# Start-up of the first projection: the low split of weight tile 0's first quarter moves from VectorE to GpSimd, and TensorE's idle filler becomes wide matmuls

A Trainium2 kernel in raw Bass, reviewed for correctness before it was run.

## The reference

~~~python
import jax, jax.numpy as jnp
from jax import lax
import numpy as np
D_MODEL = 1024
BATCH = 1
SEQ = 256
DEPTH = 2
N_HEADS = 8
N_KV_HEADS = 2
HEAD_DIM = 64
ATTN_WIDTH = N_HEADS * HEAD_DIM
KV_WIDTH = N_KV_HEADS * HEAD_DIM
WINDOW = 128
ROT_DIM = HEAD_DIM // 4
ROPE_THETA = 500000.0
HGRN_HEADS = 4
HGRN_HEAD_DIM = 128
HGRN_WIDTH = HGRN_HEADS * HGRN_HEAD_DIM
CHUNK = 64
NORM_EPS = 1e-6
MASK_VALUE = -1e30
SPLITS = (ATTN_WIDTH, KV_WIDTH, KV_WIDTH, ATTN_WIDTH,
          HGRN_WIDTH, HGRN_WIDTH, HGRN_WIDTH, HGRN_WIDTH,
          D_MODEL, D_MODEL)
IN_WIDTH = 2 * ATTN_WIDTH + 2 * KV_WIDTH + 4 * HGRN_WIDTH + 2 * D_MODEL
def rms_norm(x, w):
    xf = x.astype(jnp.float32)
    y = xf * lax.rsqrt(jnp.mean(xf * xf, axis=-1, keepdims=True) + NORM_EPS)
    return (y * w.astype(jnp.float32)).astype(x.dtype)
def partial_rope(x, positions):
    half = ROT_DIM // 2
    inv_freq = jnp.power(ROPE_THETA, -jnp.arange(half, dtype=jnp.float32) * (2.0 / ROT_DIM))
    ang = positions.astype(jnp.float32)[..., None] * inv_freq
    cos = jnp.cos(ang)[:, :, None, :]
    sin = jnp.sin(ang)[:, :, None, :]
    xr = x[..., :ROT_DIM].astype(jnp.float32)
    x1, x2 = xr[..., :half], xr[..., half:]
    rot = jnp.concatenate([x1 * cos - x2 * sin, x2 * cos + x1 * sin], axis=-1)
    return jnp.concatenate([rot.astype(x.dtype), x[..., ROT_DIM:]], axis=-1)
def sliding_window_attention(q, k, v, sinks):
    B, T = q.shape[0], q.shape[1]
    nb = T // WINDOW
    G = N_HEADS // N_KV_HEADS
    qb = q.astype(jnp.float32).reshape(B, nb, WINDOW, N_KV_HEADS, G, HEAD_DIM) * (HEAD_DIM ** -0.5)
    def band(a):
        a = a.astype(jnp.float32).reshape(B, nb, WINDOW, N_KV_HEADS, HEAD_DIM)
        prev = jnp.pad(a[:, :-1], ((0, 0), (1, 0), (0, 0), (0, 0), (0, 0)))
        return jnp.concatenate([prev, a], axis=2)
    kb, vb = band(k), band(v)
    blk = jnp.arange(nb)[:, None]
    qpos = blk * WINDOW + jnp.arange(WINDOW)[None, :]
    kpos = (blk - 1) * WINDOW + jnp.arange(2 * WINDOW)[None, :]
    delta = qpos[:, :, None] - kpos[:, None, :]
    mask = (delta >= 0) & (delta < WINDOW) & (kpos[:, None, :] >= 0)
    s = jnp.einsum('bnqhgd,bnkhd->bhgnqk', qb, kb)
    s = jnp.where(mask, s, MASK_VALUE)
    sink = sinks.astype(jnp.float32).reshape(N_KV_HEADS, G)[None, :, :, None, None, None]
    m = jnp.maximum(jnp.max(s, axis=-1, keepdims=True), sink)
    p = jnp.exp(s - m)
    p = p / (jnp.sum(p, axis=-1, keepdims=True) + jnp.exp(sink - m))
    o = jnp.einsum('bhgnqk,bnkhd->bnqhgd', p, vb)
    return o.reshape(B, T, ATTN_WIDTH)
def hgrn2_recurrence(q, k, v, logf):
    B, T, H, Dk = q.shape
    Dv = v.shape[-1]
    n = T // CHUNK
    def chunks(a):
        return a.reshape(B, n, CHUNK, H, a.shape[-1]).transpose(1, 0, 3, 2, 4)
    causal = jnp.tril(jnp.ones((CHUNK, CHUNK), dtype=bool))[:, :, None]
    def step(S, blk):
        qc, kc, vc, gc = blk
        G = jnp.cumsum(gc, axis=-2)
        diff = G[:, :, :, None, :] - G[:, :, None, :, :]
        decay = jnp.exp(jnp.where(causal, diff, MASK_VALUE))
        scores = jnp.einsum('bhtd,bhsd,bhtsd->bhts', qc, kc, decay)
        o = (jnp.einsum('bhts,bhsv->bhtv', scores, vc)
             + jnp.einsum('bhtd,bhdv->bhtv', qc * jnp.exp(G), S))
        G_end = G[:, :, -1:, :]
        S = (S * jnp.exp(G_end)[:, :, 0, :, None]
             + jnp.einsum('bhsd,bhsv->bhdv', kc * jnp.exp(G_end - G), vc))
        return S, o
    S0 = jnp.zeros((B, H, Dk, Dv), jnp.float32)
    _, o = lax.scan(step, S0, (chunks(q), chunks(k), chunks(v), chunks(logf)))
    return o.transpose(1, 0, 3, 2, 4).reshape(B, T, H, Dv)
def first_inputs(seed: int = 0) -> dict:
    key = jax.random.key(seed)
    ks = jax.random.split(key, 12)
    f32 = jnp.float32
    x = jax.random.normal(ks[0], (BATCH, SEQ, D_MODEL), f32)
    offsets = jax.random.randint(ks[1], (BATCH, 1), 0, 1024, dtype=jnp.int32)
    positions = (jnp.arange(SEQ, dtype=jnp.int32)[None, :] + offsets).astype(jnp.int32)
    norm_w = 1.0 + 0.02 * jax.random.normal(ks[2], (DEPTH, D_MODEL), f32)
    w_in = jax.random.normal(ks[3], (DEPTH, D_MODEL, IN_WIDTH), f32) * D_MODEL ** -0.5
    attn_sinks = 0.5 * jax.random.normal(ks[4], (DEPTH, N_HEADS), f32)
    hgrn_norm_w = 1.0 + 0.02 * jax.random.normal(ks[5], (DEPTH, HGRN_HEAD_DIM), f32)
    w_up_attn = jax.random.normal(ks[6], (DEPTH, ATTN_WIDTH, D_MODEL), f32) * ATTN_WIDTH ** -0.5
    w_up_hgrn = jax.random.normal(ks[7], (DEPTH, HGRN_WIDTH, D_MODEL), f32) * HGRN_WIDTH ** -0.5
    w_out = jax.random.normal(ks[8], (DEPTH, D_MODEL, D_MODEL), f32) * D_MODEL ** -0.5
    lb_logits = 0.1 * jax.random.normal(ks[9], (DEPTH, HGRN_WIDTH), f32)
    final_norm_w = 1.0 + 0.02 * jax.random.normal(ks[10], (D_MODEL,), f32)
    return {'x': x, 'positions': positions, 'norm_w': norm_w, 'w_in': w_in,
            'attn_sinks': attn_sinks, 'hgrn_norm_w': hgrn_norm_w, 'w_up_attn': w_up_attn,
            'w_up_hgrn': w_up_hgrn, 'w_out': w_out, 'lb_logits': lb_logits,
            'final_norm_w': final_norm_w}
def first_block(x, positions, norm_w, w_in, attn_sinks, hgrn_norm_w, w_up_attn, w_up_hgrn,
              w_out, lb_logits, final_norm_w):
    B, T, _ = x.shape
    split_points = [int(s) for s in np.cumsum(SPLITS)[:-1]]
    lb_soft = jax.nn.softmax(lb_logits.astype(jnp.float32), axis=0)
    lb_all = jnp.cumsum(lb_soft, axis=0) - lb_soft[0]
    for layer in range(DEPTH):
        h = rms_norm(x, norm_w[layer])
        proj = h @ w_in[layer]
        (q, k, v, z_attn, q_h, f_h, i_h, g_h, gate_attn, gate_hgrn) = jnp.split(proj, split_points, axis=-1)
        q = partial_rope(q.reshape(B, T, N_HEADS, HEAD_DIM), positions)
        k = partial_rope(k.reshape(B, T, N_KV_HEADS, HEAD_DIM), positions)
        v = v.reshape(B, T, N_KV_HEADS, HEAD_DIM)
        a = sliding_window_attention(q, k, v, attn_sinks[layer]).astype(x.dtype) * jax.nn.silu(z_attn)
        lb = lb_all[layer]
        fx = f_h.astype(jnp.float32)
        logf = jnp.log(lb + (1.0 - lb) * jax.nn.sigmoid(fx))
        kin = (1.0 - lb) * jax.nn.sigmoid(-fx)
        qin = jax.nn.silu(q_h.astype(jnp.float32))
        heads = lambda t: t.reshape(B, T, HGRN_HEADS, HGRN_HEAD_DIM)
        o = hgrn2_recurrence(heads(qin), heads(kin), heads(i_h.astype(jnp.float32)), heads(logf))
        o = o * lax.rsqrt(jnp.mean(o * o, axis=-1, keepdims=True) + NORM_EPS) * hgrn_norm_w[layer].astype(jnp.float32)
        b = o.reshape(B, T, HGRN_WIDTH).astype(x.dtype) * jax.nn.silu(g_h)
        merged = (jax.nn.sigmoid(gate_attn) * (a @ w_up_attn[layer])
                  + jax.nn.sigmoid(gate_hgrn) * (b @ w_up_hgrn[layer]))
        x = x + merged @ w_out[layer]
    return rms_norm(x, final_norm_w)
DEPTH_2 = 1
N_ATT_HEADS = 8
ATT_WIDTH = N_ATT_HEADS * HEAD_DIM
Q_BLOCK = 128
CONV_WIDTH = 512
CONV_K = 3
N_GROUPS = 4
EXPERTS_PER_GROUP = 4
N_EXPERTS = N_GROUPS * EXPERTS_PER_GROUP
TOP_K_IN_GROUP = 2
D_EXPERT = 256
PLE_DIM = 256
EPS = 1e-6
NEG_INF = -1e30
PROJ_SIZES = (ATT_WIDTH, ATT_WIDTH, ATT_WIDTH, N_ATT_HEADS,
              CONV_WIDTH, CONV_WIDTH, CONV_WIDTH, D_MODEL, D_MODEL)
PROJ_WIDTH = 3 * ATT_WIDTH + N_ATT_HEADS + 3 * CONV_WIDTH + 2 * D_MODEL
def rms_norm_2(x, g):
    xf = x.astype(jnp.float32)
    y = xf * lax.rsqrt(jnp.mean(xf * xf, axis=-1, keepdims=True) + EPS)
    return (y * g.astype(jnp.float32)).astype(x.dtype)
def split_offsets():
    offs, acc = [], 0
    for s in PROJ_SIZES[:-1]:
        acc += s
        offs.append(acc)
    return offs
def forgetting_attention(q, k, v, log_f):
    b, s, h, d = q.shape
    n_blocks = s // Q_BLOCK
    c = jnp.cumsum(log_f, axis=1).transpose(0, 2, 1)
    qh = q.transpose(0, 2, 1, 3)
    kh = k.transpose(0, 2, 1, 3)
    vh = v.transpose(0, 2, 1, 3)
    q_blocks = jnp.moveaxis(qh.reshape(b, h, n_blocks, Q_BLOCK, d), 2, 0)
    c_blocks = jnp.moveaxis(c.reshape(b, h, n_blocks, Q_BLOCK), 2, 0)
    key_pos = jnp.arange(s)
    scale = HEAD_DIM ** -0.5
    def one_block(args):
        qb, cqb, blk = args
        q_pos = blk * Q_BLOCK + jnp.arange(Q_BLOCK)
        logits = jnp.einsum('bhqd,bhkd->bhqk', qb, kh).astype(jnp.float32) * scale
        logits = logits + (cqb[..., :, None] - c[..., None, :])
        causal = key_pos[None, :] <= q_pos[:, None]
        logits = jnp.where(causal, logits, NEG_INF)
        probs = jax.nn.softmax(logits, axis=-1)
        return jnp.einsum('bhqk,bhkd->bhqd', probs.astype(vh.dtype), vh)
    out = lax.map(one_block, (q_blocks, c_blocks, jnp.arange(n_blocks)))
    out = out.transpose(1, 0, 3, 2, 4).reshape(b, s, h * d)
    return out
def causal_short_conv(u, w):
    s = u.shape[1]
    u_pad = jnp.pad(u, ((0, 0), (CONV_K - 1, 0), (0, 0)))
    y = w[0] * u_pad[:, 0:s]
    for j in range(1, CONV_K):
        y = y + w[j] * u_pad[:, j:j + s]
    return y
def hierarchical_moe(h, w_rg, b_rg, w_re, b_re, w_gate, w_up, w_down):
    b, s, d = h.shape
    ht = h.reshape(b * s, d)
    g_logits = (ht @ w_rg + b_rg).astype(jnp.float32)
    g_prob = jax.nn.softmax(g_logits, axis=-1)
    g_val, g_idx = lax.top_k(g_prob, 1)
    e_logits = (ht @ w_re + b_re).astype(jnp.float32)
    e_logits = e_logits.reshape(-1, N_GROUPS, EXPERTS_PER_GROUP)
    e_in = jnp.take_along_axis(e_logits, g_idx[:, :, None], axis=1)[:, 0]
    e_prob = jax.nn.softmax(e_in, axis=-1)
    e_val, e_idx = lax.top_k(e_prob, TOP_K_IN_GROUP)
    e_val = e_val / jnp.sum(e_val, axis=-1, keepdims=True)
    gate = g_val * e_val
    global_idx = g_idx * EXPERTS_PER_GROUP + e_idx
    combine = jnp.sum(jax.nn.one_hot(global_idx, N_EXPERTS, dtype=jnp.float32)
                      * gate[..., None], axis=1)
    a = jnp.einsum('td,edf->tef', ht, w_gate)
    u = jnp.einsum('td,edf->tef', ht, w_up)
    hid = jax.nn.silu(a) * u * combine[..., None].astype(ht.dtype)
    out = jnp.einsum('tef,efd->td', hid, w_down)
    return out.reshape(b, s, d)
def second_inputs(seed: int = 0) -> dict:
    key = jax.random.key(seed)
    ks = jax.random.split(key, 24)
    L, D = DEPTH_2, D_MODEL
    f32 = jnp.float32
    def nrm(k, shape, scale):
        return jax.random.normal(k, shape, f32) * scale
    def gain(k, shape):
        return 1.0 + 0.05 * jax.random.normal(k, shape, f32)
    return {
        "x": nrm(ks[0], (BATCH, SEQ, D), 1.0),
        "p": nrm(ks[1], (DEPTH_2, BATCH, SEQ, PLE_DIM), 1.0),
        "attn_norm_g": gain(ks[2], (L, D)),
        "w_in": nrm(ks[3], (L, D, PROJ_WIDTH), D ** -0.5),
        "b_f": 1.0 + 3.0 * jax.random.uniform(ks[4], (L, N_ATT_HEADS), f32),
        "q_norm_g": gain(ks[5], (L, HEAD_DIM)),
        "k_norm_g": gain(ks[6], (L, HEAD_DIM)),
        "conv_w": nrm(ks[7], (L, CONV_K, CONV_WIDTH), CONV_K ** -0.5),
        "w_out_att": nrm(ks[8], (L, ATT_WIDTH, D), ATT_WIDTH ** -0.5),
        "w_out_conv": nrm(ks[9], (L, CONV_WIDTH, D), CONV_WIDTH ** -0.5),
        "w_o": nrm(ks[10], (L, D, D), D ** -0.5),
        "ffn_norm_g": gain(ks[11], (L, D)),
        "w_rg": nrm(ks[12], (L, D, N_GROUPS), D ** -0.5),
        "b_rg": nrm(ks[13], (L, N_GROUPS), 0.01),
        "w_re": nrm(ks[14], (L, D, N_EXPERTS), D ** -0.5),
        "b_re": nrm(ks[15], (L, N_EXPERTS), 0.01),
        "w_gate": nrm(ks[16], (L, N_EXPERTS, D, D_EXPERT), D ** -0.5),
        "w_up": nrm(ks[17], (L, N_EXPERTS, D, D_EXPERT), D ** -0.5),
        "w_down": nrm(ks[18], (L, N_EXPERTS, D_EXPERT, D), D_EXPERT ** -0.5),
        "ple_norm_g": gain(ks[19], (L, D)),
        "w_pg": nrm(ks[20], (L, D, D), D ** -0.5),
        "w_ple": nrm(ks[21], (L, PLE_DIM, D), PLE_DIM ** -0.5),
    }
def second_block(x, p, attn_norm_g, w_in, b_f, q_norm_g, k_norm_g, conv_w, w_out_att,
              w_out_conv, w_o, ffn_norm_g, w_rg, b_rg, w_re, b_re, w_gate, w_up, w_down,
              ple_norm_g, w_pg, w_ple):
    b, s, _ = x.shape
    offs = split_offsets()
    for i in range(DEPTH_2):
        h = rms_norm_2(x, attn_norm_g[i])
        proj = h @ w_in[i]
        q, k, v, f_logit, cb, cc, cu, ga, gb = jnp.split(proj, offs, axis=-1)
        q = rms_norm_2(q.reshape(b, s, N_ATT_HEADS, HEAD_DIM), q_norm_g[i])
        k = rms_norm_2(k.reshape(b, s, N_ATT_HEADS, HEAD_DIM), k_norm_g[i])
        v = v.reshape(b, s, N_ATT_HEADS, HEAD_DIM)
        log_f = jax.nn.log_sigmoid(f_logit.astype(jnp.float32) + b_f[i].astype(jnp.float32))
        y_att = forgetting_attention(q, k, v, log_f)
        y_conv = cb * causal_short_conv(cc * cu, conv_w[i])
        merged = (jax.nn.sigmoid(ga) * (y_att @ w_out_att[i])
                  + jax.nn.sigmoid(gb) * (y_conv @ w_out_conv[i]))
        x = x + merged @ w_o[i]
        h2 = rms_norm_2(x, ffn_norm_g[i])
        x = x + hierarchical_moe(h2, w_rg[i], b_rg[i], w_re[i], b_re[i],
                                 w_gate[i], w_up[i], w_down[i])
        h3 = rms_norm_2(x, ple_norm_g[i])
        x = x + jax.nn.sigmoid(h3 @ w_pg[i]) * (p[i] @ w_ple[i])
    return x
def setup_inputs(seed=0):
    out = dict(first_inputs(seed))
    for name, value in second_inputs(seed + 1).items():
        if name != "x":
            out[name + "_2"] = value
    return out
def reference(
    x, positions, norm_w, w_in, attn_sinks, hgrn_norm_w, w_up_attn, w_up_hgrn, w_out, lb_logits,
    final_norm_w, p_2, attn_norm_g_2, w_in_2, b_f_2, q_norm_g_2, k_norm_g_2, conv_w_2,
    w_out_att_2, w_out_conv_2, w_o_2, ffn_norm_g_2, w_rg_2, b_rg_2, w_re_2, b_re_2, w_gate_2,
    w_up_2, w_down_2, ple_norm_g_2, w_pg_2, w_ple_2,
):
    x = first_block(
        x, positions, norm_w, w_in, attn_sinks, hgrn_norm_w, w_up_attn, w_up_hgrn, w_out,
        lb_logits, final_norm_w,
    )
    return second_block(
        x, p_2, attn_norm_g_2, w_in_2, b_f_2, q_norm_g_2, k_norm_g_2, conv_w_2, w_out_att_2,
        w_out_conv_2, w_o_2, ffn_norm_g_2, w_rg_2, b_rg_2, w_re_2, b_re_2, w_gate_2, w_up_2,
        w_down_2, ple_norm_g_2, w_pg_2, w_ple_2,
    )
_drawn_inputs = setup_inputs
def setup_inputs(seed=0):
    import zlib
    import numpy as np
    out = dict(_drawn_inputs(seed))
    spreads = {}
    factors = {'attn_sinks': 8.0,
     'lb_logits': 6.515,
     'q_norm_g_2': 3.968,
     'k_norm_g_2': 4.785,
     'b_rg_2': 3.176,
     'b_re_2': 21.435,
     'ple_norm_g_2': 6.364}
    for name, (base, spread) in spreads.items():
        noise = np.random.default_rng([zlib.crc32(name.encode()), seed]).standard_normal(out[name].shape)
        drawn = base * np.exp(spread * noise) if base else spread * noise
        out[name] = __import__('jax').numpy.asarray(drawn.astype(out[name].dtype))
    for name, factor in factors.items():
        out[name] = (out[name] * factor).astype(out[name].dtype)
    return out
~~~

## The kernel before

This version passed the check below.

Parts that the change does not touch are left out, as marked.

~~~python
from contextlib import ExitStack
import numpy as np
import concourse.bass as bass
from concourse import mybir
F32 = mybir.dt.float32
F32R = mybir.dt.float32r
I32 = mybir.dt.int32
U8 = mybir.dt.uint8
U32 = mybir.dt.uint32
ALU = mybir.AluOpType
ACT = mybir.ActivationFunctionType
AX = mybir.AxisListType.X
P = 128
TT = 2
D = 1024
HEAD = 64
KT = D // P
W = 512
RING = 3
EPS = 1e-6
MASKED = -1e30
LEVELS = ["quad", 3, 4, 5, 6, 7, 8]
GATE_FLOOR = -43.0
N_MASKS = len(LEVELS) - 3
# ... lines 25 to 44 left out
TM = T2 + NT2
EXPERTS = 16
STEPS = 16
# ... lines 48 to 54 left out
EXPERT_TILES = step_tiles()
AT_TILE = {key: TM + 1 + i for i, key in enumerate(EXPERT_TILES)}
TG = TM + 1 + len(EXPERT_TILES)
WHOLE_TILES = [AT_TILE["up%d" % part, s] for s in range(3, STEPS - 1, 4) for part in range(2)]
WINDOWS = [(0, 1), (0,), (1,), (1,)]
LAST_PIECES = [(0, 0, W), (1, 0, W // 2), (1, W // 2, W)]
OUT_PIECES = [(tt, 0, W) for tt in range(TT)] + [(tt, W + a, W + b) for tt, a, b in LAST_PIECES]
# ... lines 62 to 106 left out
COLS = ["norm_w", "attn_norm", "final_norm", "lb", "hgrn", "ffn_norm", "ple_norm", "conv", "q_gain", "k_gain"]
COL_COUNT = dict(norm_w=2 * KT, attn_norm=KT, final_norm=KT, lb=2 * 4, hgrn=2, ffn_norm=KT,
# ... lines 109 to 113 left out
N_COLS = _n
LAYER_COLS = 4 + 4 + 1 + 8
def build(nc, A, out):
    ctx = ExitStack()
    with ctx:
        def sb(name, shape, dt=F32):
            return ctx.enter_context(nc.sbuf_tensor("sb_" + name, shape, dt))
        def sem(name):
            return ctx.enter_context(nc.semaphore(name))
        raw = sb("raw", [P, RING, 2048])
        w_hi = sb("w_hi", [P, RING, 2048], F32R)
        w_lo = sb("w_lo", [P, RING, 2048], F32R)
        x = sb("x", [P, TT, D])
        xm = sb("xm", [P, TT * D])
# ... lines 128 to 153 left out
        arena_end = nc.sbuf_base
        ident = sb("ident", [P, P])
        amask = sb("amask", [P, 4, P])
        lmask = sb("lmask", [P, N_MASKS, 32], U8)
# ... lines 158 to 215 left out
        E = [xm[:, 0:1024], xm[:, 1024:2048]]
# ... lines 217 to 245 left out
        pl, pg = pl_t, pg_t
        raws = [raw[:, i, :] for i in range(RING)] + [raw3[:, :]]
        his = [w_hi[:, i, :] for i in range(RING)] + [w_hi3[:, :]]
        los = [w_lo[:, i, :] for i in range(RING)] + [w_lo3[:, :]]
        xT = raw3[:, :].rearrange("p (k t) -> p k t", k=KT)
        x_hi, x_lo = (t[:, :].rearrange("p (t k q) -> p t k q", t=TT, k=KT) for t in (w_hi3, w_lo3))
# ... lines 252 to 279 left out
        mm = [ctx.enter_context(nc.psum_tensor(f"mm{i}", [P, 1024], F32)) for i in range(2)]
        aux = [ctx.enter_context(nc.psum_tensor(f"aux{i}", [P, 1024], F32)) for i in range(2)]
# ... lines 282 to 296 left out
        names = ("ident_ready", "iota_ready", "amask_ready", "cols_ready", "setup_pe", "lb_in", "lb_exp",
# ... lines 298 to 309 left out
                 "scatter_ready", "y_half", "tail_T_ready", "pg_half",
                 "pg_ready", "final_ready", "out_done", "selneg_ready", "tri_ready", "setup_chain", "angle_chain", "level_seen", "load_begun", "first_loaded0", "first_loaded1", "quarter_hi", "quarter_lo", "half_loaded0", "half_loaded1", "first_quarter", "x_half_T", "half_hi", "half_lo",
                 "dve_chain", "act_chain", "pool_chain")
        S = {n: sem(n) for n in names}
# ... lines 314 to 421 left out
            sp.wait_ge(S["out_done"], 16 * len(OUT_PIECES))
        @block.gpsimd
        def _(pool):
            angle_count = [0]
            def step(ins):
                angle_count[0] += 1
                ins.then_inc(S["angle_chain"], 1)
                pool.wait_ge(S["angle_chain"], angle_count[0])
            def rope_angles():
                inv_freq = [float(np.float32(np.power(np.float32(500000.0), np.float32(-i * (2.0 / 16))))) for i in range(8)]
                pool.wait_ge(in_pos, 16)
                step(pool.tensor_copy(st[:, 56:58], pos_i[:]))
                for i in range(8):
                    ins = pool.tensor_scalar(rope_t[:, 0, :, i], st[:, 56:58], inv_freq[i], None, ALU.mult)
                step(ins)
                step(pool.tensor_scalar(rope_t[:, 1], rope_t[:, 0], 1.0 / (2 * np.pi), None, ALU.mult))
                step(pool.tensor_scalar(rope_t[:, 1], rope_t[:, 1], 12582912.0, None, ALU.add))
                step(pool.tensor_scalar(rope_t[:, 1], rope_t[:, 1], 12582912.0, None, ALU.subtract))
                part1 = 6.28125
                part2 = 2029.0 / 2 ** 20
                part3 = 2 * np.pi - part1 - part2
                for c in (part1, part2, part3):
                    step(pool.tensor_scalar(rope_t[:, 2], rope_t[:, 1], c, None, ALU.mult))
                    step(pool.tensor_tensor(rope_t[:, 0], rope_t[:, 0], rope_t[:, 2], ALU.subtract))
                step(pool.tensor_scalar(rope_t[:, 4], rope_t[:, 0], np.pi / 2, None, ALU.add))
                step(pool.tensor_scalar(rope_t[:, 3], rope_t[:, 4], float(np.pi), 2 * np.pi, ALU.is_gt, ALU.mult))
                step(pool.tensor_tensor(rope_t[:, 4], rope_t[:, 4], rope_t[:, 3], ALU.subtract))
                step(pool.tensor_copy(rope_t[:, 5], rope_t[:, 0]))
                top = 3.1415925
                pool.tensor_scalar(rope_t[:, 4:6], rope_t[:, 4:6], top, -top, ALU.min, ALU.max).then_inc(S["rope_in"], 1)
            pool.memset(ident[:], 0.0).then_inc(S["pool_chain"], 1)
            pool.wait_ge(S["pool_chain"], 1)
            pool.affine_select(out=ident[:], in_=ident[:], compare_op=ALU.not_equal, fill=1.0, base=0,
                               pattern=[[-1, P]], channel_multiplier=1).then_inc(S["ident_ready"], 1)
            pool.iota(iota_t, pattern=[[1, P]], base=0, channel_multiplier=0).then_inc(S["iota_ready"], 1)
            pool.iota(iota_s, pattern=[[0, N_MASKS]], base=0, channel_multiplier=1).then_inc(S["iota_ready"], 1)
            load_rows(pool, rows[1:], in_rows)
            for b in range(4):
                i = pool.memset(amask[:, b, :], 0.0)
            i.then_inc(S["pool_chain"], 1)
            pool.wait_ge(S["pool_chain"], 2)
            pool.affine_select(out=amask[:, 0, :], in_=amask[:, 0, :], compare_op=ALU.is_gt, fill=MASKED, base=0,
                               pattern=[[1, P]], channel_multiplier=-1)
            for b in (1, 3):
                i = pool.affine_select(out=amask[:, b, :], in_=amask[:, b, :], compare_op=ALU.is_ge, fill=MASKED,
                                       base=0, pattern=[[-1, P]], channel_multiplier=1)
            i.then_inc(S["amask_ready"], 1)
            pool.wait_ge(in_x[1], 16)
            pool.dma_start(lcols_all[:, :, LAYER_COLS - 8:], A["attn_sinks"].partition_broadcast(P)).then_inc(in_sinks, 16)
            pool.dma_start(pos_i[:].unsqueeze(2), A["positions"].rearrange("(t p one) -> p t one", p=P, one=1),
                           allow_slow_non_contiguous=True).then_inc(in_pos, 16)
            rope_angles()
            pool.dma_start(ffn_gain[:], A["ffn_norm_g_2"].rearrange("(p k) -> p k", k=KT)).then_inc(S["ffn_gain_in"], 16)
            pool.wait_ge(S["pT_ready"], 6)
            pool.memset(wf_hi[:].bitcast(F32), 0.0)
            pool.memset(wf_lo[:].bitcast(F32), 0.0).then_inc(S["wf_zero"], 1)
            pool.wait_ge(S["b_ready"], 2)
            pool.memset(selneg, 0.0).then_inc(S["pool_chain"], 1)
            pool.memset(tri, 1.0).then_inc(S["pool_chain"], 1)
            pool.wait_ge(S["pool_chain"], 4)
            sel3 = selneg.rearrange("h (g c) -> h g c", g=8)
            pool.affine_select(out=sel3, in_=sel3, compare_op=ALU.not_equal, fill=-1.0, base=0,
                               pattern=[[-1, 8], [0, P]], channel_multiplier=1).then_inc(S["pool_chain"], 1)
            pool.wait_ge(S["pool_chain"], 5)
            pool.affine_select(out=sel3, in_=sel3, compare_op=ALU.not_equal, fill=-1.0, base=-64,
                               pattern=[[-1, 8], [0, P]], channel_multiplier=1).then_inc(S["selneg_ready"], 1)
            pool.affine_select(out=tri[:, 0:P], in_=tri[:, 0:P], compare_op=ALU.is_ge, fill=0.0, base=0,
                               pattern=[[1, P]], channel_multiplier=-1).then_inc(S["tri_ready"], 1)
            pool.wait_ge(S["aT_lo_ready"], 5)
            pool.iota(counted[:, 0:256], pattern=[[1, 256]], base=1, channel_multiplier=0).then_inc(S["iota_done"], 1)
            pool.iota(counted[:, 256:258], pattern=[[P, 2]], base=1, channel_multiplier=1).then_inc(S["iota_done"], 1)
            def of_x(t, tt):
                return t[:, tt, :, 64:128].rearrange("p k q -> p q k")
            def late_low(tt):
                return pool.tensor_tensor(of_x(x_lo, tt), x[:, tt, W:2 * W].rearrange("p (q k) -> p q k", k=KT),
# ... lines 497 to 504 left out
                               ).then_inc(S["quarter_ready"], 1)
        @block.tensor
        def _(pe):
            pe.sem_inc(tile_done, RING)
            for p in range(2):
                pe.sem_inc(mm_free[p], 1)
                pe.sem_inc(aux_free[p], 1)
            def products(dst, lhs, k, tt, rhs, start, stop):
                a_hi = lhs[0][:, k, tt * P:(tt + 1) * P]
                a_lo = lhs[1][:, k, tt * P:(tt + 1) * P]
                pe.matmul(dst, a_hi, rhs[0], start=start, stop=False, skip_group_check=True)
                pe.matmul(dst, a_hi, rhs[1], start=False, stop=False, skip_group_check=True)
                return pe.matmul(dst, a_lo, rhs[0], start=False, stop=stop, skip_group_check=True)
            def tile_parts(t, n, width=2048):
                return [w[slot(t)][:, 0:width].rearrange("p (k n) -> p k n", n=n) for w in (his, los)]
            def use_tile(t, sofar, body, n, width=2048, first_half=None):
                if first_half is None:
                    pe.wait_ge(lo_split, sofar + (RING + 1))
                body(tile_parts(t, n, width)).then_inc(tile_done, 1)
            def products_T(dst, w, k, c, acts, start, stop):
                cs = slice(c * P, (c + 1) * P)
                pe.matmul(dst, w[0][:, k, cs], acts[0][:, k, :], start=start, stop=False, skip_group_check=True)
                pe.matmul(dst, w[0][:, k, cs], acts[1][:, k, :], start=False, stop=False, skip_group_check=True)
                return pe.matmul(dst, w[1][:, k, cs], acts[0][:, k, :], start=False, stop=stop, skip_group_check=True)
            def first_products(dst, w, acts, acts_wait, first_half):
                for k in range(2):
                    if first_half == 1 and k == 0:
                        pe.wait_ge(S["first_quarter"], 1)
                    else:
                        pe.wait_ge(S["half_hi"], first_half)
                    acts_wait(k)
                    for c in range(4):
                        cs = slice(c * P, (c + 1) * P)
                        for a in range(2):
                            pe.matmul(dst[:, c * 256:(c + 1) * 256], w[0][:, k, cs], acts[a][:, k, :],
                                      start=k == 0 and a == 0 and c % 2 == 0, stop=False, skip_group_check=True)
                pe.wait_ge(S["half_lo"], first_half)
                for k in range(2):
                    for c in range(4):
                        pe.matmul(dst[:, c * 256:(c + 1) * 256], w[1][:, k, c * P:(c + 1) * P], acts[0][:, k, :],
                                  start=False, stop=False, skip_group_check=True)
            def group_T(tiles, first, sofar, acts, turn, acts_wait=None, between=None, mid=None, first_half=None):
                pair, value = turn
                pe.wait_ge(mm_free[pair], value)
                for j in range(len(tiles)):
                    def body(parts):
                        for k in range(4):
                            if first_half is not None and j == 0 and k == 2:
                                pe.wait_ge(lo_split, sofar + (RING + 1))
                            if mid is not None and j == 0 and k == 2:
                                mid()
                            if first_half is not None and j == 1 and k == 0:
                                pe.wait_ge(S["half_lo"], first_half + 1)
                            if first_half is not None and j == 1 and k == 2:
                                pe.wait_ge(lo_split, sofar + (RING + 2))
                            if first_half is not None and j == 0 and k < 2:
                                if k == 0:
                                    first_products(mm[pair], parts, acts, acts_wait, first_half)
                                continue
                            if acts_wait is not None:
                                acts_wait(j * 4 + k)
                            for c in range(4):
                                last = products_T(mm[pair][:, c * 256:(c + 1) * 256], parts, k, c,
                                                  [a[:, j * 4:j * 4 + 4] for a in acts],
                                                  j == 0 and k == 0 and c % 2 == 0, j == len(tiles) - 1 and k == 3)
                        return last
                    use_tile(first + j, sofar + j, body, W, first_half=first_half)
                    if between is not None:
                        between(j)
            def group(tiles, first, sofar, lhs, turn, lhs_wait=None, between=None, mid=None, in_aux=False, first_half=None, mid_at=2):
                pair, value = turn
                banks, free = (aux, aux_free) if in_aux else (mm, mm_free)
                n_tiles = len(tiles)
                for j, tile in enumerate(tiles):
                    nk, n = tile[2], tile[4]
                    if j == 0:
                        pe.wait_ge(free[pair], value)
                    def body(parts):
                        for k in range(nk):
                            if first_half is not None and k == 0:
                                pe.wait_ge(S["half_lo"], first_half + j)
                            if first_half is not None and k == 2:
                                pe.wait_ge(lo_split, sofar + (RING + 1 + j))
                            if mid is not None and j == 0 and k == mid_at:
# ... lines 589 to 595 left out
                        return last
                    use_tile(first + j, sofar + j, body, n, nk * n, first_half)
                    if between is not None:
                        between(j)
# ... lines 600 to 605 left out
            def transposes(turn, blocks):
                ps = begin(turn)
                for i, b in enumerate(blocks):
                    last = pe.transpose(ps[:, i * P:(i + 1) * P], b, ident[:])
                end(turn, last)
            def x_transposes(turn, h, halves):
# ... lines 612 to 636 left out
                    for i in (j, n + j):
                        last = pe.matmul(ps[:, i * keys:(i + 1) * keys], qpart(heads[i], qtt), kpart(heads[i], keys),
                                         start=True, stop=not bias2)
                    if bias2:
                        for i in (j, n + j):
                            r, h = slice(64 * (i // n), 64 * (i // n) + 64), heads[i]
                            last = pe.matmul(ps[:, i * keys:(i + 1) * keys], selneg[r, h * P:(h + 1) * P], cT[r, 0:keys],
                                             start=False, stop=True)
                end(turn, last)
            def p_transposes(turn, u, n):
                pe.wait_ge(S["p_normed"], n * 3 + (u + 1))
                transposes(turn, [s_ring[:, u % 2, i * P:(i + 1) * P] for i in range(8)])
            def pv(turn, u, n, vpart, shared):
                pe.wait_ge(S["pT_ready"], n * 3 + (u + 1))
                ps = begin(turn)
                p_of = pT[:, :].rearrange("p (m q) -> p m q", q=P)
                if u == 0 and shared:
                    for kv in range(2):
                        for odd in range(2):
                            last = pe.matmul(ps[64 * odd:64 * odd + 64, 2 * kv * P:2 * (kv + 1) * P], vpart(4 * kv, 0),
                                             p_of[:, 4 * kv:4 * kv + 4, :].rearrange("p (c o) q -> p c o q", o=2)[:, :, odd, :],
                                             start=True, stop=True, skip_group_check=True)
                elif u == 0:
                    for h in range(8):
                        last = pe.matmul(ps[64 * (h % 2):64 * (h % 2) + 64, h // 2 * P:(h // 2 + 1) * P], vpart(h, 0),
                                         p_of[:, h, :], start=True, stop=True, skip_group_check=True)
                else:
                    for c in range(2):
                        for kt in range(2):
                            for odd in range(2):
                                i = 2 * c + odd
                                last = pe.matmul(ps[64 * odd:64 * odd + 64, c * P:(c + 1) * P], vpart(unit_heads(u)[i], kt),
                                                 p_of[:, 2 * i + kt, :], start=kt == 0, stop=kt == 1, skip_group_check=True)
                end(turn, last)
            def keep_busy(times):
                for i in range(times):
                    pe.matmul(aux[0][:, W:W + P], ident[:], ident[:], start=True, stop=True)
            pe.wait_ge(S["ident_ready"], 1)
            keep_busy(4)
            pe.wait_ge(in_norm_w, 16)
            pe.transpose(mm[1][:, 0:2 * KT], colrows[0:2 * KT, :], ident[0:2 * KT, 0:2 * KT]).then_inc(S["setup_pe"], 1)
            keep_busy(2)
            pe.wait_ge(in_x[0], 16)
            begin((1, 1))
            for k in range(4):
                for tt in range(TT):
                    last = pe.transpose(aux[1][:, k * 256 + tt * P:k * 256 + (tt + 1) * P], x[:, tt, k * P:(k + 1) * P], ident[:])
                if k == 1:
                    last.then_inc(S["x_half_T"], 1)
            end((1, 1), last)
            keep_busy(2)
            for L in range(2):
                def job(name):
                    return AUX1.turn(name, L)
                def level(j):
                    name = f"L{j}"
                    pe.wait_ge(S["W_ready"], level_count(j, L))
                    ps = begin(job(name))
                    e = E[j % 2 == 0] if j != "quad" else None
                    if j == 8:
                        for h in range(4):
                            last = pe.matmul(ps[:, h * P:(h + 1) * P], e[:, h * 256:h * 256 + P],
                                             e[:, h * 256 + P:h * 256 + 256], start=True, stop=True)
                    elif j == 7:
                        for i in range(8):
                            rows_ = slice(64 * (i % 2), 64 * (i % 2) + 64)
                            last = pe.matmul(ps[rows_, (i // 2) * 64:(i // 2 + 1) * 64], e[:, i * P:i * P + 64],
                                             e[:, i * P + 64:(i + 1) * P], start=True, stop=True, skip_group_check=True)
                    else:
                        a, b = (fT, logf) if j == "quad" else (e, e)
                        for i in range(8):
                            for n in range(0, 4, 2 if j == 6 else 1):
                                keys = i * P + 32 * n
                                queries = keys + 32 if j == 6 else keys
                                last = pe.matmul(ps[32 * n:32 * n + 32, i * 32:(i + 1) * 32], a[:, keys:keys + 32],
                                                 b[:, queries:queries + 32], start=True, stop=True, skip_group_check=True)
                    end(job(name), last)
                def hgrn_out():
                    pe.wait_ge(S["acc_ready"], L + 1)
                    pe.wait_ge(S["near_spread"], 4 * L + 4)
                    pe.wait_ge(S["sc128_ready"], L + 1)
                    pe.wait_ge(S["vh_ready"], L + 1)
                    ps = begin(job("OH"))
                    for h in range(4):
                        v0, v1 = (vh[:, tt, h * P:(h + 1) * P] for tt in range(2))
                        pe.matmul(ps[:, h * P:(h + 1) * P], acc[:, 2 * h * P:(2 * h + 1) * P], v0, start=True, stop=True)
                        dst = ps[:, W + h * P:W + (h + 1) * P]
                        pe.matmul(dst, acc[:, (2 * h + 1) * P:(2 * h + 2) * P], v1, start=True, stop=False)
# ... lines 725 to 746 left out
                def col_transposes():
                    if L == 0:
                        pe.wait_ge(in_rows, 16 * 9)
                        pe.transpose(mm[1][:, W:W + N_COLS], colrows, ident[0:N_COLS, 0:N_COLS]).then_inc(S["setup_pe"], 1)
                after = {0: [col_transposes], 1: [lambda: spread_r(job("RB"), L + 1)], 6: [lambda: level("quad")], 8: [lambda: level(3)],
                         9: [lambda: level(4)], 10: [q_transposes, k_transposes],
# ... lines 753 to 767 left out
                for i, name in enumerate(GROUPS1[:11]):
                    form = group_T if name in ("fh", "qh", "z") else group
                    form(B1_TILES[t:t + 2], t, L * NT1 + t, hT, MM1.turn(name, L),
                         hT_part(L * 2) if i == 0 else None, between_from(t),
                         (lambda: x_transposes(job("N1"), 1, L * 2 + 2)) if i == 0 else None,
                         first_half=L * 2 + 1 if i == 0 else None)
                    if i == 0:
                        pe.wait_ge(S["cols_ready"], 1)
# ... lines 776 to 836 left out
            for i, name in enumerate(GROUPS2[:10]):
                form = group_T if name in ("cc", "cu", "cb") else group
                form(B2_TILES[t:t + 2], T2 + t, T2 + t, hT, MM2.turn(name), hT_part(4) if i == 0 else None,
                     between_from(t), (lambda: x_transposes(job("N1"), 1, 6)) if i == 0 else None,
                     first_half=5 if i == 0 else None)
                t += 2
            for i, name in enumerate(("b0", "a0", "b1", "a1")):
# ... lines 844 to 870 left out
            def late_transposes():
                ps = begin(job("R1"))
                for tt in range(TT):
# ... lines 874 to 877 left out
                    for k in range(4):
                        last = pe.transpose(ps[:, k * 256 + tt * P:k * 256 + (tt + 1) * P], x[:, tt, (4 + k) * P:(5 + k) * P], ident[:])
                end(job("R1"), last)
            def ranks():
# ... lines 882 to 909 left out
            ple(1, 1, 1).then_inc(tile_done, 1)
            keep_busy(3)
            pe.wait_ge(S["pick_ready"], 2)
            pe.wait_ge(S["x_hi_ready"], 3)
# ... lines 914 to 976 left out
            def hidden_T(s):
# ... lines 978 to 980 left out
                for k in range(2):
                    for w in WINDOWS[s % 4]:
                        last = pe.transpose(aux[1][:, W + k * 256 + w * P:W + k * 256 + (w + 1) * P],
                                            hid[:, s % 2, w, k * P:(k + 1) * P], ident[:])
                last.then_inc(S["eT_ready"], 1)
            def down(s):
# ... lines 987 to 1024 left out
            def tail_transposes(h, m):
                pe.wait_ge(x_ready, 9 + 2 * h + m)
                for kk in (4 * h + 2 * m, 4 * h + 2 * m + 1):
                    for tt in range(TT):
                        last = pe.transpose(tail_T(kk)[:, tt * P:(tt + 1) * P], x[:, tt, kk * P:(kk + 1) * P], ident[:])
                last.then_inc(S["tail_T_ready"], 1)
            scatter(0, 0)
# ... lines 1032 to 1062 left out
        def _(act):
# ... lines 1064 to 1076 left out
            def hi(t, width, sofar, loads):
                act.wait_ge(raw_loaded[slot(t)], loads)
                act.wait_ge(tile_done, sofar + 1)
                act.activation(w_hi[:, slot(t), 0:width], raw[:, slot(t), 0:width], ACT.Copy).then_inc(hi_split, 1)
            def hi_in_halves(t, sofar, loads, stage):
                act.wait_ge(S["half_loaded%d" % (t % NT1)], stage * 16 + 16)
                act.wait_ge(tile_done, sofar + 1)
                act.activation(w_hi[:, slot(t), 0:1024], raw[:, slot(t), 0:1024], ACT.Copy).then_inc(S["half_hi"], 1)
                act.wait_ge(raw_loaded[slot(t)], loads)
                act.activation(w_hi[:, slot(t), 1024:2048], raw[:, slot(t), 1024:2048], ACT.Copy).then_inc(hi_split, 1)
            def squares(h, halves):
                if halves is not None:
# ... lines 1089 to 1134 left out
            act.wait_ge(S["half_loaded0"], 16)
            act.activation(w_hi[:, 0, 0:W], raw[:, 0, 0:W], ACT.Copy).then_inc(S["first_quarter"], 1)
            act.wait_ge(aux_ready[1], 1)
            first_high(2)
            first_high(3)
            act.activation(w_hi[:, 0, W:1024], raw[:, 0, W:1024], ACT.Copy).then_inc(S["half_hi"], 1)
            act.wait_ge(raw_loaded[0], 32)
            act.activation(w_hi[:, 0, 1024:2048], raw[:, 0, 1024:2048], ACT.Copy).then_inc(hi_split, 1)
            squares(0, None)
            hi_in_halves(1, 1, 32, 0)
# ... lines 1145 to 1397 left out
            for tt in range(TT):
                ins = act.activation(diag[:, tt, :], ident[:], ACT.Copy, scale=slot_of[:, tt:tt + 1])
            ins.then_inc(S["slot_diag_ready"], 1)
            act.wait_ge(S["ffn_gain_in"], 16)
# ... lines 1402 to 1494 left out
        def _(dve):
# ... lines 1496 to 1533 left out
            def low(t, width, sofar):
                dve.wait_ge(hi_split, sofar + RING + 1)
                tt_(w_lo[:, slot(t), 0:width], raw[:, slot(t), 0:width], w_hi[:, slot(t), 0:width].bitcast(F32), ALU.subtract
                    ).then_inc(lo_split, 1)
            def low_first_half(t, n):
                dve.wait_ge(S["half_hi"], n + 1)
                tt_(w_lo[:, slot(t), 0:1024], raw[:, slot(t), 0:1024], w_hi[:, slot(t), 0:1024].bitcast(F32), ALU.subtract
                    ).then_inc(S["half_lo"], 1)
            def low_second_half(t, sofar):
                dve.wait_ge(hi_split, sofar + RING + 1)
                tt_(w_lo[:, slot(t), 1024:2048], raw[:, slot(t), 1024:2048], w_hi[:, slot(t), 1024:2048].bitcast(F32), ALU.subtract
                    ).then_inc(lo_split, 1)
            link(dve.memset(one[:, 0:1], EPS))
# ... lines 1547 to 1562 left out
            def make_diag():
                for tt in range(TT):
                    ins = ts_(diag[:, tt, :], ident[:], r[:, tt:tt + 1], ALU.mult)
                ins.then_inc(S["diag_ready"], 1)
            def take_rB(turn):
# ... lines 1568 to 1631 left out
                p = s_ring[:, u % 2, :].rearrange("p (h k) -> p h k", h=nh)
                tt_(p, p, ast[:, 0, a:a + nh].unsqueeze(2).broadcast_to([P, nh, 1024 // nh]), ALU.mult
                    ).then_inc(S["p_normed"], 1)
            def merge(turn, done, gate, c, n, other=None):
                pair, value = turn
                dve.wait_ge(tile_done, done)
                dve.wait_ge(S["gate_ready"], n)
                mine = by_half_of(gate, c)
                ins = tt_(mine, mine, mm[pair][:, :], ALU.mult)
                release(ins, mm_free[pair], value)
                if other is not None:
                    link(tt_(mine, mine, by_half_of(other, c), ALU.add))
                    dve.sem_inc(S["merged"], 1)
            def rest_H(turn, c, use):
                pair, value = turn
                dve.wait_ge(aux_ready[pair], value)
                for j in range(2):
                    k = 4 * c + 2 * j
                    dve.wait_ge(hT_hi_ready, use * KT + (k + 2))
                    tt_(hT_lo[:, k:k + 2, :].rearrange("p k t -> p (k t)"), aux[pair][:, j * W:(j + 1) * W],
                        hT_hi[:, k:k + 2, :].rearrange("p k t -> p (k t)").bitcast(F32), ALU.subtract).then_inc(hT_lo_ready, 2)
                dve.wait_ge(hT_lo_ready, use * KT + (4 * c + 4))
                dve.sem_inc(aux_free[pair], 1)
            def add_x(turn, done, c, banks=mm, free=mm_free):
                pair, value = turn
                dve.wait_ge(tile_done, done)
                cs = slice(c * W, (c + 1) * W)
                ins = tt_(x[:, :, cs], x[:, :, cs], banks[pair][:, :].rearrange("p (t n) -> p t n", t=TT), ALU.add)
                release(ins, free[pair], value)
            def first_low(k):
                dve.wait_ge(hT_hi_ready, k + 1)
                dve.scalar_tensor_tensor(out=hT_lo[:, k, :], in0=aux[1][:, k * 256:(k + 1) * 256], scalar=gain[:, k:k + 1],
                                         in1=hT_hi[:, k, :].bitcast(F32), op0=ALU.mult, op1=ALU.subtract).then_inc(hT_lo_ready, 1)
            dve.wait_ge(S["x_half_T"], 1)
            dve.wait_ge(hT_hi_ready, 2)
            first_low(0)
            first_low(1)
            dve.wait_ge(S["first_quarter"], 1)
            tt_(w_lo[:, 0, 0:W], raw[:, 0, 0:W], w_hi[:, 0, 0:W].bitcast(F32), ALU.subtract)
            dve.wait_ge(aux_ready[1], 1)
            dve.wait_ge(hT_hi_ready, 4)
            first_low(2)
            first_low(3)
            dve.wait_ge(hT_lo_ready, 4)
            dve.sem_inc(aux_free[1], 1)
            dve.wait_ge(S["half_hi"], 1)
            tt_(w_lo[:, 0, W:1024], raw[:, 0, W:1024], w_hi[:, 0, W:1024].bitcast(F32), ALU.subtract).then_inc(S["half_lo"], 1)
            low_second_half(0, 0)
            for h in range(2):
                dve.wait_ge(in_x[h], 16)
                dve.sem_inc(x_ready, 1)
            low_first_half(1, 1)
            rest_T(AUX1.turn("N1"), 1, gain, 0)
            low_second_half(1, 1)
            def take_cols():
                dve.wait_ge(S["setup_pe"], 2)
                hold(dve.tensor_copy(cols[:], mm[1][:, W:W + N_COLS]))
                dve.sem_inc(S["cols_ready"], 1)
                lb0 = cols[:, COL_AT["lb"]:COL_AT["lb"] + 4]
                lb1 = cols[:, COL_AT["lb"] + 4:COL_AT["lb"] + 8]
                hold(tt_(hst[:, 16:20], lb0, lb1, ALU.max))
                tt_(hst[:, 8:12], lb0, hst[:, 16:20], ALU.subtract)
                hold(tt_(hst[:, 12:16], lb1, hst[:, 16:20], ALU.subtract))
                dve.sem_inc(S["lb_in"], 1)
            def bounds():
                dve.wait_ge(S["lb_exp"], 1)
                hold(tt_(hst[:, 16:20], hst[:, 0:4], hst[:, 4:8], ALU.add))
                hold(dve.reciprocal(hst[:, 20:24], hst[:, 16:20]))
                tt_(lower, hst[:, 0:4], hst[:, 20:24], ALU.mult)
                hold(tt_(lower_next, hst[:, 4:8], hst[:, 20:24], ALU.mult))
                tt_(lcols_all[:, 0, 0:4], lower, lower, ALU.subtract)
                dve.tensor_copy(lcols_all[:, 0, 8:9], cols[:, COL_AT["hgrn"]:COL_AT["hgrn"] + 1])
                hold(dve.memset(lcols_all[:, 0, 4:8], 1.0))
                hold(tt_(lcols_all[:, 0, 4:8], lcols_all[:, 0, 4:8], lcols_all[:, 0, 0:4], ALU.subtract))
                dve.wait_ge(in_sinks, 16)
            def later_gains():
# ... lines 1708 to 2049 left out
            def constants():
# ... lines 2051 to 2063 left out
                dve.memset(wr[:, :, 20:32], 0.0)
                tt_(fold, ident[:, 0:20], ident[:, 32:52], ALU.add)
                link(tt_(wr[:, :, 0:20], wr[:, :, 0:20], gains_of("ffn_norm").unsqueeze(2).broadcast_to([P, KT, 20]), ALU.mult))
                for j in (2, 3):
                    ins = tt_(fold, fold, ident[:, 32 * j:32 * j + 20], ALU.add)
                    if j == 2:
                        link(ins)
# ... lines 2071 to 2286 left out
def kernel(**inputs):
# ... lines 2288 to 2291 left out
    for name, value in inputs.items():
        a = np.ascontiguousarray(value)
        arrays[f"in_{name}"] = a
        ap = nc.dram_tensor(f"in_{name}", a.shape, mybir.dt.from_np(a.dtype), kind="ExternalInput").ap()
# ... lines 2296 to 2298 left out
    out = nc.dram_tensor("out", (1, TT * P, D), F32, kind="ExternalOutput").ap()
# ... lines 2300 to 2303 left out
~~~

## The change

The change shortens VectorE's critical path at kernel start. GpSimd, idle at that moment, computes the low part of the first 512 columns of weight tile 0. It signals with a second increment of `first_quarter`, which TensorE awaits before its low-part products. The filler that keeps TensorE active becomes one streaming matmul of n×128 columns over a broadcast identity, in place of several 128-column matmuls.

~~~diff
--- before.py
+++ after.py
@@ -455,8 +455,11 @@
                                pattern=[[-1, P]], channel_multiplier=1).then_inc(S["ident_ready"], 1)
             pool.iota(iota_t, pattern=[[1, P]], base=0, channel_multiplier=0).then_inc(S["iota_ready"], 1)
             pool.iota(iota_s, pattern=[[0, N_MASKS]], base=0, channel_multiplier=1).then_inc(S["iota_ready"], 1)
             load_rows(pool, rows[1:], in_rows)
+            pool.wait_ge(S["first_quarter"], 1)
+            pool.tensor_tensor(w_lo[:, 0, 0:W], raw[:, 0, 0:W], w_hi[:, 0, 0:W].bitcast(F32), ALU.subtract
+                               ).then_inc(S["first_quarter"], 1)
             for b in range(4):
                 i = pool.memset(amask[:, b, :], 0.0)
             i.then_inc(S["pool_chain"], 1)
             pool.wait_ge(S["pool_chain"], 2)
@@ -538,8 +541,10 @@
                         for a in range(2):
                             pe.matmul(dst[:, c * 256:(c + 1) * 256], w[0][:, k, cs], acts[a][:, k, :],
                                       start=k == 0 and a == 0 and c % 2 == 0, stop=False, skip_group_check=True)
                 pe.wait_ge(S["half_lo"], first_half)
+                if first_half == 1:
+                    pe.wait_ge(S["first_quarter"], 2)
                 for k in range(2):
                     for c in range(4):
                         pe.matmul(dst[:, c * 256:(c + 1) * 256], w[1][:, k, c * P:(c + 1) * P], acts[0][:, k, :],
                                   start=False, stop=False, skip_group_check=True)
@@ -670,22 +675,25 @@
                 end(turn, last)
             def keep_busy(times):
                 for i in range(times):
                     pe.matmul(aux[0][:, W:W + P], ident[:], ident[:], start=True, stop=True)
+            def keep_streaming(n):
+                pe.matmul(aux[0][:, W:W + n * P].rearrange("p (a b) -> p a b", a=n), ident[:],
+                          ident[:, :].unsqueeze(1).broadcast_to([P, n, P]), start=True, stop=True)
             pe.wait_ge(S["ident_ready"], 1)
-            keep_busy(4)
+            keep_streaming(4)
             pe.wait_ge(in_norm_w, 16)
             pe.transpose(mm[1][:, 0:2 * KT], colrows[0:2 * KT, :], ident[0:2 * KT, 0:2 * KT]).then_inc(S["setup_pe"], 1)
-            keep_busy(2)
+            keep_streaming(2)
             pe.wait_ge(in_x[0], 16)
             begin((1, 1))
             for k in range(4):
                 for tt in range(TT):
                     last = pe.transpose(aux[1][:, k * 256 + tt * P:k * 256 + (tt + 1) * P], x[:, tt, k * P:(k + 1) * P], ident[:])
                 if k == 1:
                     last.then_inc(S["x_half_T"], 1)
             end((1, 1), last)
-            keep_busy(2)
+            keep_streaming(3)
             for L in range(2):
                 def job(name):
                     return AUX1.turn(name, L)
                 def level(j):
@@ -1665,10 +1673,8 @@
             dve.wait_ge(S["x_half_T"], 1)
             dve.wait_ge(hT_hi_ready, 2)
             first_low(0)
             first_low(1)
-            dve.wait_ge(S["first_quarter"], 1)
-            tt_(w_lo[:, 0, 0:W], raw[:, 0, 0:W], w_hi[:, 0, 0:W].bitcast(F32), ALU.subtract)
             dve.wait_ge(aux_ready[1], 1)
             dve.wait_ge(hT_hi_ready, 4)
             first_low(2)
             first_low(3)
~~~

## The check

The check is the build for the chip, then a run in the instruction-level simulator with its race detector on. The run must end, and the outputs must be finite and agree with the reference within bounds. The ways it can end:

A. it passes
B. a data race: two accesses to the same memory (SBUF, PSUM or DRAM) that nothing orders, a PSUM bank conflict among them
C. a semaphore race: a wait that different increments can meet, or an increment or clear that is not ordered with a wait and can change what the wait sees
D. deadlock or hang: instructions wait on each other for ever, whether the build finds the cycle, the simulator stops, or the run times out
E. NaN or inf turns up in an output or on the way
F. wrong values: finite, but they differ from the reference by more than the check allows
G. a read of memory that was never written or still holds another tile's data, or an access out of bounds
H. the build refuses the kernel: no space, an operand or instruction that the hardware rules do not allow, or a check of the builder such as low-precision accumulation
I. the chip stops the program with an error

## The review, before the run

**`w_lo[:, 0, 0:W]`.** The writer is now GpSimd and the reader is TensorE. The low products with k = 0 read exactly columns 0:512. They follow `pe.wait_ge(S["half_lo"], first_half)` and, for `first_half == 1`, `pe.wait_ge(S["first_quarter"], 2)`. Only layer 0 passes 1; the later calls pass 3 and 5, whose splits stay whole on VectorE. The next writer of slot 0 is VectorE for tile 3. It waits on `hi_split`, ScalarE waits on `tile_done >= 4`, and TensorE raises that after its own wait for 2. Safe.

**`w_hi[:, 0, 0:W]`.** ScalarE writes it and increments `first_quarter` to 1, and GpSimd waits for 1. ScalarE rewrites the slot for tile 3 only after `tile_done`, which is behind GpSimd's increment through TensorE. Safe.

**`raw[:, 0, 0:W]`, load side.** ScalarE waits on `half_loaded0` before its copy, so the data has landed before GpSimd starts. Safe.

**`raw[:, 0, 0:W]`, reuse.** This place deserves the least trust. RING is 3, so tile 3 should be loaded by DMA into raw slot 0. The loader is not shown, but the credit scheme points to its wait. TensorE waits for `lo_split` at `sofar + (RING + 1)`, so `lo_split` starts with RING credits. Those credits suit a loader waiting for `sofar + 1`. For tile 3 that is `lo_split >= 4`, meaning the low split of tile 0 is finished and raw is free.

Before the change this covered every raw reader. The quarter subtract, the `W:1024` subtract and `low_second_half(0, 0)` all ran in VectorE's order, and the last raises `lo_split`.

After the change the fourth `lo_split` increment still comes from `low_second_half(0, 0)`. On the way there VectorE waits on `hT_hi_ready`, `aux_ready[1]`, `hT_lo_ready`, `half_hi` and `hi_split`. None of them follows GpSimd's subtract. The only signal of that subtract is `first_quarter` = 2, and only TensorE waits for it. TensorE passes the order on through `tile_done`, which protects `w_hi` and `w_lo` but not a DMA gated by `lo_split`.

GpSimd's read of raw and the DMA write of tile 3 would then be unordered. In time GpSimd probably wins: 512 two-input elements at about 2.6 cycles take about 1.1 µs. However, it stands behind `load_rows`, and a race detector asks for an order, not for luck. If the loader waits on `tile_done` instead, the hazard is closed. That would hold raw until the matmuls end, which is unlikely in a kernel tuned this finely.

**`first_quarter` counts.** ScalarE adds 1, and GpSimd adds 1 only after seeing 1. A wait for 1 can be met first only by ScalarE, and a wait for 2 needs both. No ambiguity.

**Deadlock.** GpSimd now blocks after `load_rows` and before `amask`, the sinks, the positions and the rope angles. ScalarE's quarter copy follows `half_loaded0` and early x work. In the shown code nothing on that path needs a later GpSimd result. `ident_ready`, `iota_ready` and the row loads come earlier.

**Filler matmuls.** `aux[0][:, W:W + n * P]` with n = 4 covers columns 512 to 1023, exactly the second bank. The values n = 2 and n = 3 stay inside it. The output and moving operand are both [128, n, 128], and the partition dimension is untouched. The next use of aux[0] is later in TensorE's own order. The 512-column limit is met. Safe.

**Operand rules and numerics.** GpSimd touches only SBUF here. `late_low` already has GpSimd write a low part into float32r memory, so the dtype form is accepted. The subtraction is the same fp32 operation on the same values. Each core handles its own partitions.

Chances: A 33%, B 56%, C 3%, D 2%, E 0.5%, F 1.5%, G 1%, H 2.5%, I 0.5%.

Forecast: B

## The result

The version failed with a data race.

~~~text
RaceCondition: Single-core race (core 0)
WRITE(sb_raw) without proper synchronization with prior op READ(sb_raw) which is Pool instruction #19, but this WRITE is only synchronized with Pool instructions through #9. The current op is SDMA packets on HWDGE queue of SP (qSPDynamicHW) engines 0,1,2,3,4,5,6,7,8,9,10,11,12,13,14,15 (#8 on engine 0).
Prior Instruction I-836 :  PL TensorTensor wait:S[first_quarter]>=1 out=[dt.float32r@sb_w_lo_set:[[6144, 128], [1, 512]]] in=[dt.float32@sb_raw_set:[[6144, 128], [1, 512]], dt.float32@sb_w_hi_set:[[6144, 128], [1, 512]]] op=AluOpType.subtract  update:S[first_quarter]++1
Current Instruction I-90 :  SP DMACopy out=[dt.float32@sb_raw_set:[[6144, 128], [512, 2], [1, 512]]] in=[dt.float32@in_w_in_set+2753792:[[5376, 128], [688128, 2], [1, 512]]] queue=qSPDynamicHW mode=Copy oob_is_err=True cce_op=AluOpType.bypass single_packet=False ant_dge_precooked=True  update:S[raw_loaded0]+=16
~~~

## The repair

A later version passed the same check. Against the failing version:

~~~diff
--- before.py
+++ after.py
@@ -1676,18 +1676,19 @@
             first_low(1)
             dve.wait_ge(aux_ready[1], 1)
             dve.wait_ge(hT_hi_ready, 4)
             first_low(2)
             first_low(3)
             dve.wait_ge(hT_lo_ready, 4)
             dve.sem_inc(aux_free[1], 1)
             dve.wait_ge(S["half_hi"], 1)
             tt_(w_lo[:, 0, W:1024], raw[:, 0, W:1024], w_hi[:, 0, W:1024].bitcast(F32), ALU.subtract).then_inc(S["half_lo"], 1)
+            dve.wait_ge(S["first_quarter"], 2)
             low_second_half(0, 0)
             for h in range(2):
                 dve.wait_ge(in_x[h], 16)
                 dve.sem_inc(x_ready, 1)
             low_first_half(1, 1)
             rest_T(AUX1.turn("N1"), 1, gain, 0)
             low_second_half(1, 1)
             def take_cols():
                 dve.wait_ge(S["setup_pe"], 2)
~~~

## Why

The fault is a read that moved to another engine while the release of the buffer it reads stayed where it was. Before the change, VectorE ran `tt_(w_lo[:, 0, 0:W], raw[:, 0, 0:W], ...)` ahead of `low_second_half(0, 0)`. That call ends in `.then_inc(lo_split, 1)`, so its increment came after all VectorE reads of tile 0 in slot 0 of `raw`.

The change deletes that line and adds `pool.tensor_tensor(w_lo[:, 0, 0:W], raw[:, 0, 0:W], ...)` on GpSimd. Its one signal is the second increment of `first_quarter`. The only new waiter for 2 is TensorE, in `first_products`. That orders the read of `w_lo` by the matmuls and, through `tile_done`, the later rewriting of `w_hi` and `w_lo`. It did not order the refill of `raw`.

VectorE goes on to `low_second_half(0, 0)` through waits on `hT_hi_ready`, `aux_ready[1]`, `hT_lo_ready`, `half_hi` and `hi_split`. None of these waits is shown to follow the GpSimd instruction, and the tool confirms that no order reached the load. `lo_split` can thus rise while GpSimd has still to read columns 0:512.

The tool names these two accesses. The earlier one is I-836, the Pool `TensorTensor` that waits for `S[first_quarter]>=1` and reads `sb_raw`. The later one is I-90, an SP `DMACopy` into `sb_raw` that updates `S[raw_loaded0]+=16`. Neither `sb_raw` operand prints an offset, so both start at column 0 of slot 0. The DMA writes 2 × 512 columns, which cover the 512 being read.

The DMA's source offset is 2753792 = 512 × 5376 + 1280. That is row 512 and column 1280 of a layer's `w_in`. Column 1280 is where `q_h` starts (512 + 128 + 128 + 512), so this is a later tile reusing the slot. The DMA was ordered only after Pool instruction #9, and the subtract is #19.

The repair is one line, `dve.wait_ge(S["first_quarter"], 2)`, placed just before `low_second_half(0, 0)`. VectorE cannot raise `lo_split` for tile 0 until GpSimd's subtract has completed, so a load that waits on VectorE's release also waits for GpSimd. This is a real cure: it adds the missing order and hides nothing. The diff holds no other line. TensorE's own wait for 2 is still needed, because `half_lo` rises before the new VectorE wait and the k = 0 low products follow `half_lo`.

The filler matmuls and the float32r output on GpSimd are unchanged in the version that passed, so neither caused the failure.

The loader's wait is in lines left out. That it waits on `lo_split` is inferred from the credit arithmetic and from where the repair works. The evidence rules out a wait that follows TensorE's low products of tile 0, since TensorE waits for GpSimd before them. What the extra VectorE wait costs in time is not shown.

## On a chip

It could do harm on a chip: the Trainium skill, "Trainium Architecture — The Big Picture", says engines run in parallel and synchronise only through semaphores, so the DMA may overwrite the quarter before GpSimd reads it. `w_lo` would then hold the new weights minus the old high part, which gives finite wrong products. Whether the timing ever allows this was not run; the skill's "SBUF — State Buffer" page says a VectorE instruction with two SBUF inputs can block a GpSimd instruction that reads SBUF, and such a block would delay the read.

## The review in hindsight

The forecast B was right, and so was the place. The deciding step was to treat `raw` separately from `w_lo` and to ask who releases it: "The only signal of that subtract is `first_quarter` = 2, and only TensorE waits for it." It also asked whether VectorE's path to `lo_split` follows GpSimd and found that it does not. The tool reported exactly that pair, a Pool read of `raw` and a later SP load. The review marked the loader's wait as inferred, which was proper because those lines are left out.

One small flaw lies outside the fault. "`late_low` already has GpSimd write a low part into float32r memory" was given as settled. `x_lo` is a view of `w_lo3`, and no printed line gives that buffer's dtype. The run settles the point another way: the failing version was built and simulated as far as the DMA that conflicts with this instruction, and the repaired one passed with the same GpSimd line.

## What to carry to other kernels

When an instruction moves to another engine, list its inputs as well as its output. Where an input buffer is refilled later and its release was implied by the old engine's program order, that release, or the refill itself, must now wait for the new reader. A wait added for the consumer of the result need not protect the source. Find each semaphore that lets the source be refilled and check that its increment comes after the new reader is done. The repair orders this with a wait ahead of the increment in `low_second_half(0, 0)`.
